# A change to a kernel

A Trainium2 kernel in raw Bass. Each change is traced through the code before it is run; then its result is given, and at the end why.

## The inputs

From the reference program:

~~~python
D_MODEL = 1024
BATCH = 1
SEQ = 1024
DEPTH = 1
DSWA_PATTERNS = ((128, 1), (512, 4), (2048, 16))
DSWA_GROUPS = 3
DSWA_HEADS = 4
DSWA_HEAD_DIM = 64
DSWA_BLOCK = 128
CONV_CH = 256
CONV_WIDTH = 31
GLA_HEADS = 4
GLA_DK = 64
GLA_DV = 128
GLA_GATE_RANK = 16
GLA_TAU = 16.0
GLA_CHUNK = 64
SB_HEADS = 4
SB_HEAD_DIM = 64
SB_BLOCK = 128
N_BRANCH = 4
D_FF = 4 * D_MODEL
NORM_EPS = 1e-6
A_QK = DSWA_GROUPS * DSWA_HEADS * DSWA_HEAD_DIM
A_OUT = DSWA_HEADS * DSWA_HEAD_DIM
C_QK = GLA_HEADS * GLA_DK
C_V = GLA_HEADS * GLA_DV
D_W = SB_HEADS * SB_HEAD_DIM
IN_SPLITS = (A_QK, A_QK, A_QK, 2 * CONV_CH, C_QK, C_QK, C_V, C_V, GLA_GATE_RANK, D_W, D_W, D_W, N_BRANCH * D_MODEL)
IN_WIDTH = sum(IN_SPLITS)
kernel_name = "hybrid_gated_parallel_mixer_block"
_drawn_inputs = setup_inputs
def setup_inputs(seed: int = 0) -> dict:
    key = jax.random.key(seed)
    ks = jax.random.split(key, 26)
    L, D = DEPTH, D_MODEL
    def nrm(k, shape, scale):
        return jax.random.normal(k, shape, jnp.float32) * scale
    def gain(k, shape):
        return 1.0 + nrm(k, shape, 0.05)
    return {
        "x": nrm(ks[0], (BATCH, SEQ, D), 1.0),
        "c": nrm(ks[1], (BATCH, D), 1.0),
        "w_ada": nrm(ks[2], (L, D, 6 * D), 0.5 * D ** -0.5),
        "b_ada": nrm(ks[3], (L, 6 * D), 0.02),
        "g_mix": gain(ks[4], (L, D)),
        "w_in": nrm(ks[5], (L, D, IN_WIDTH), D ** -0.5),
        "q_gain": gain(ks[6], (L, DSWA_HEAD_DIM)),
        "k_gain": gain(ks[7], (L, DSWA_HEAD_DIM)),
        "conv_w": nrm(ks[8], (L, CONV_WIDTH, CONV_CH), CONV_WIDTH ** -0.5),
        "conv_b": nrm(ks[9], (L, CONV_CH), 0.02),
        "conv_ln_g": gain(ks[10], (L, CONV_CH)),
        "conv_ln_b": nrm(ks[11], (L, CONV_CH), 0.02),
        "gla_w_gate": nrm(ks[12], (L, GLA_GATE_RANK, C_QK), GLA_GATE_RANK ** -0.5),
        "gla_b_gate": nrm(ks[13], (L, C_QK), 0.1),
        "gla_o_gain": gain(ks[14], (L, GLA_DV)),
        "w_br_a": nrm(ks[15], (L, A_OUT, D), A_OUT ** -0.5),
        "w_br_b": nrm(ks[16], (L, CONV_CH, D), CONV_CH ** -0.5),
        "w_br_c": nrm(ks[17], (L, C_V, D), C_V ** -0.5),
        "w_br_d": nrm(ks[18], (L, D_W, D), D_W ** -0.5),
        "w_out": nrm(ks[19], (L, D, D), D ** -0.5),
        "g_mlp": gain(ks[20], (L, D)),
        "w_up": nrm(ks[21], (L, D, D_FF), D ** -0.5),
        "w_down": nrm(ks[22], (L, D_FF, D), D_FF ** -0.5),
    }
def setup_inputs(seed=0):
    import zlib
    import numpy as np
    out = dict(_drawn_inputs(seed))
    spreads = {}
    factors = {'q_gain': 8.0,
     'k_gain': 8.0,
     'conv_b': 8.0,
     'conv_ln_g': 5.552,
     'conv_ln_b': 27.231,
     'gla_b_gate': 4.487,
     'gla_o_gain': 5.514}
    for name, (base, spread) in spreads.items():
        noise = np.random.default_rng([zlib.crc32(name.encode()), seed]).standard_normal(out[name].shape)
        drawn = base * np.exp(spread * noise) if base else spread * noise
        out[name] = __import__('jax').numpy.asarray(drawn.astype(out[name].dtype))
    for name, factor in factors.items():
        out[name] = (out[name] * factor).astype(out[name].dtype)
    return out
~~~

## The kernel

This version passes the check below. Parts that the changes do not touch are left out, as marked.

~~~python
from contextlib import ExitStack
import concourse.bass as bass
from concourse import mybir
F32 = mybir.dt.float32
F32R = mybir.dt.float32r
U8 = mybir.dt.uint8
I32 = mybir.dt.int32
ACT = mybir.ActivationFunctionType
ALU = mybir.AluOpType
AX = mybir.AxisListType
P = 128
D = 1024
S = 1024
KT = D // P
HALF = 512
NH = S // HALF
# ... lines 17 to 28 left out
V_BADA, V_GMIX, V_GMLP, V_CB, V_LNG, V_LNB, V_BG, V_OG, V_QG, V_KG, V_C = 0, 48, 56, 64, 66, 68, 70, 72, 73, 74, 75
V_ROWS = V_C + KT
# ... lines 31 to 34 left out
def sems(nc, ctx, *names):
    Kernel.in_use += [nc.alloc_semaphore(n) for n in names]
    return Kernel.in_use[-len(names):]
# ... lines 38 to 40 left out
    nc.all_engine_barrier()
def feature_tiles(ap):
    return ap.rearrange("(t p) c -> p t c", p=P)
ADA_COLS = 2
# ... lines 45 to 51 stand in the diff
    def __init__(self, nc, k, ctx, w_in):
        self.nc, self.k = nc, k
        self.w_view = w_in[0].rearrange("(t p) n -> p t n", p=P)
        self.raw = ctx.enter_context(nc.sbuf_tensor("dn_raw", [P, 2, KT, P], F32))
# ... lines 56 to 61 left out
        self.hi_ready, self.lo_ready, self.done, self.copied = (
            nc.alloc_semaphore(f"dn_{s}") for s in ("hi_ready", "lo_ready", "done", "copied"))
# ... lines 64 to 79 left out
    def at(self, own, extra, j):
        s, width = self.slot(j), self.tiles[j][1]
        return own[:, s, :, 0:width] if s < 2 else extra[:, s - 2, :, 0:width]
    def raw_at(self, j):
        return self.at(self.raw, self.raw_x if j < self.SLOTS else None, j)
    def hi_at(self, j):
        return self.at(self.hi, self.hi_x if j < self.SLOTS else None, j)
    def lo_at(self, j):
        return self.at(self.lo, self.lo_x if j < self.SLOTS else None, j)
    def load(self, sp, j):
        column, width, row = self.tiles[j]
        if j >= self.SLOTS:
            sp.wait_ge(self.lo_ready, self.before(j) + 1)
        sp.dma_start(self.raw_at(j), self.w_view[:, :, column:column + width]).then_inc(self.loaded[self.slot(j)], 16)
    def split(self, act, j):
        act.wait_ge(self.loaded[self.slot(j)], 16 if j < self.SLOTS else 16 * (j // 2))
        if j >= self.SLOTS:
            act.wait_ge(self.done, NH * (self.before(j) + 1))
        self.nc.scalar.activation(self.hi_at(j), self.raw_at(j), ACT.Copy).then_inc(self.hi_ready, 1)
    def low(self, pool, j):
        pool.wait_ge(self.hi_ready, j + 1)
        self.nc.gpsimd.tensor_tensor(self.lo_at(j), self.raw_at(j), self.hi_at(j).bitcast(F32), ALU.subtract).then_inc(self.lo_ready, 1)
    def product(self, out, j, h, t0=0, t1=KT):
        cols = slice(h * HALF, (h + 1) * HALF)
        return split_product(self.nc, out, self.hi_at(j)[:, t0:t1], self.lo_at(j)[:, t0:t1],
                             self.k.h_hi[:, t0:t1, cols], self.k.h_lo[:, t0:t1, cols], first=(t0 == 0), last=(t1 == KT))
    def half(self, pe, j, h):
        pe.wait_ge(self.lo_ready, j + 1)
        pe.wait_ge(self.copied, h + 1 if j == OPENING else NH * (j - 1) + h + 1)
        self.product(self.ps[0:self.tiles[j][1], h, :], j, h).then_inc(self.done, 1)
    def copy(self, act, j, h):
        width = self.tiles[j][1]
        act.wait_ge(self.done, NH * j + h + 1)
# ... lines 113 to 125 left out
    def pieces(self, pe, count):
        for _ in range(count):
            g, part = divmod(self.piece, 3)
            j, h = self.first_gate + g // NH, g % NH
            if part == 0:
                pe.wait_ge(self.lo_ready, j + 1)
                pe.wait_ge(self.copied, NH * (j - 1) + h + 1)
            last = self.product(self.ps[:, h, :], j, h, self.PARTS[part], self.PARTS[part + 1])
            if part == 2:
                last.then_inc(self.done, 1)
            self.piece += 1
    def serve(self, act, halves):
        while self.served < halves:
            j, h = self.first_gate + self.served // NH, self.served % NH
            self.copy(act, j, h)
            if h == 1 and j + 2 < len(self.tiles):
                self.split(act, j + 2)
# ... lines 143 to 161 left out
def stage_front(nc, k, dense, x, c, w_ada, b_ada, g_mix, g_mlp, conv_w, conv_b, ln_g, ln_b, b_gate, o_gain, q_gain, k_gain):
    PAD = CONV_WIDTH - 1
    C = CONV_CH // P
    N_TILES = dense.first_gate
    CHUNKS = [(M_SH1 + f, M_SC1 + f) for f in range(0, KT, ADA_COLS)]
    OPEN_CHUNKS = len(CHUNKS)
# ... lines 168 to 188 stand in the diff
        c_rows = ctx.enter_context(nc.sbuf_tensor("c_rows", [KT, P], F32))
        ada_sum = ctx.enter_context(nc.sbuf_tensor("ada_sum", [P, 2 * ADA_COLS * P], F32))
        ss = ctx.enter_context(nc.sbuf_tensor("fr_ss", [P, S // P], F32))
        rinv_x = ctx.enter_context(nc.sbuf_tensor("fr_rinv", [P, S // P], F32))
        base = -(-nc.sbuf_base // 64) * 64
        def at(name, offset, shape, dt=F32):
            return nc.alloc_sbuf_tensor_at(name, shape, dt, offset=base + offset)
        KB = 1024
        ada = at("ada", 0, [P, ADA_RING, KT, 2, ADA_COLS * P])
# ... lines 198 to 201 left out
        x_own = at("x_rows", 88 * KB, [P, X_OWN, D])
# ... lines 203 to 212 left out
        open_ps = ctx.enter_context(nc.psum_tensor("fr_open_ps", [P, 4, HALF], F32))
        ps_v = ctx.enter_context(nc.psum_tensor("ps_v", [P, HALF], F32))
        ps_m = ctx.enter_context(nc.psum_tensor("ps_m", [P, HALF], F32))
        ps_stat = open_ps[:, 0:2, :]
        vec_zeroed, vec_in, const_step, const_ready, vec_turned, vec_taken = sems(
            nc, ctx, "vec_zeroed", "vec_in", "const_step", "const_ready", "vec_turned", "vec_taken")
# ... lines 219 to 225 stand in the diff
             "h_hi_ready", "full_ready", "h_lo_ready")))
        padding, sig_ready, gated, tapped, mean_done, centred_ready, squared, var_done, logged, rooted, normed, scaled, swished, cv_out = sems(
            nc, ctx, *(f"cv_{s}" for s in (
                "padding", "sig_ready", "gated", "tapped", "mean_done", "centred_ready", "squared", "var_done", "logged", "rooted", "normed",
                "scaled", "swished", "out")))
        block = ctx.enter_context(nc.Block())
        TT = S // P
# ... lines 233 to 243 left out
        def x_rows(tt):
            return x_own[:, tt] if tt < X_OWN else x_lent[:, tt - X_OWN]
        def late_slot(i):
            return ada[:, i % LATE_RING // 2, :, i % 2]
# ... lines 248 to 250 left out
        def open_bank(j, h):
            return dense.ps[:, h, :] if j == 0 else open_ps[:, 2 * (j - 1) + h, :]
# ... lines 253 to 256 left out
        def _(sp):
            def load_x(tt):
                sp.dma_start(x_rows(tt), x_view[:, tt]).then_inc(x_in[tt], 16)
# ... lines 260 to 276 stand in the diff
            sp.wait_ge(vec_zeroed, 1)
            for row, src in vec[vec_first:]:
                sp.dma_start(vec_rows[row:row + src.shape[0], :], src).then_inc(vec_in, 16)
# ... lines 280 to 293 left out
            for n in range(2, OPEN_CHUNKS):
# ... lines 295 to 297 left out
            late = 0
            for j in range(dense.SLOTS, N_TILES + 2):
                dense.load(sp, j)
                if late < LATE and load_step(late) == j:
                    load_late(late)
                    late += 1
# ... lines 304 to 311 left out
        def _(pool):
            nc.gpsimd.memset(k.ident[:, :], 0.0)
            nc.gpsimd.memset(k.ones[:, :], 1.0)
            nc.gpsimd.memset(k.eps[:, :], EPS)
            nc.gpsimd.memset(k.reach[:, :], 1.0).then_inc(const_step, 1)
            pool.wait_ge(const_step, 1)
            nc.gpsimd.affine_select(out=k.ident[:, :], in_=k.ident[:, :], compare_op=ALU.not_equal, fill=1.0,
# ... lines 319 to 327 stand in the diff
        def _(act):
            def root(tt):
                act.wait_ge(x_in[tt], 16)
                nc.scalar.activation(x_square[:, :], x_rows(tt), ACT.Square, scale=D ** -0.5, accum_out=ss[:, tt:tt + 1]).then_inc(x_squared, 1)
# ... lines 332 to 334 left out
                nc.scalar.activation(rinv_x[:, tt:tt + 1], ss[:, tt:tt + 1], ACT.Ln, bias=k.eps[:, 0:1]).then_inc(x_logged, 1)
                act.wait_ge(x_logged, tt + 1)
                nc.scalar.activation(rinv_x[:, tt:tt + 1], rinv_x[:, tt:tt + 1], ACT.Exp, scale=-0.5).then_inc(x_rooted, 1)
            def take(tt):
                act.wait_ge(turned, 2 * tt + 1)
                nc.scalar.activation(xn[:, 0:4, tt * P:(tt + 1) * P], turned_view(tt, 0), ACT.Copy).then_inc(taken_act, 1)
            act.wait_ge(vec_zeroed, 1)
            act.dma_start(c_rows[:, :], c_view).then_inc(c_in, 16)
# ... lines 343 to 348 left out
            take(0)
            root(3)
            take(1)
            root(4)
            take(2)
            root(5)
            take(3)
            root(6)
            take(4)
            root(7)
# ... lines 359 to 366 stand in the diff
                    act.wait_ge(taken_act, TT)
                if f == KT // 2:
                    act.wait_ge(taken_dve, TT)
                affine = dict(scale=k.scale1[:, f:f + 1], bias=k.mod[:, M_SH1 + f:M_SH1 + f + 1])
# ... lines 371 to 381 stand in the diff
                    act.wait_ge(dense.done, NH * j + h + 1)
                    nc.scalar.activation(padded[:, j, PAD + h * HALF:PAD + (h + 1) * HALF], open_bank(j, h), ACT.Copy).then_inc(dense.copied, 1)
            dense.split(act, dense.SLOTS)
            dense.split(act, dense.SLOTS + 1)
            for j in range(C, 2 * C):
                for h in range(NH):
                    act.wait_ge(dense.done, NH * j + h + 1)
                    src = open_bank(j, h) if j < OPENING else dense.ps[:, h, :]
                    nc.scalar.activation(sg[:, j - C, h * HALF:(h + 1) * HALF], src, ACT.Sigmoid).then_inc(dense.copied, 1)
            for j in range(2 * C, N_TILES):
                dense.copy(act, j, 0)
                if j < N_TILES - 1:
                    dense.copy(act, j, 1)
                    dense.split(act, j + 2)
# ... lines 396 to 405 left out
                    for c in range(C):
                        act.wait_ge(scaled, c + 1)
                        nc.scalar.activation(sq[:, c, :], centred[:, c, :], ACT.Sigmoid).then_inc(swished, 1)
# ... lines 409 to 418 stand in the diff
                for q in range(2):
                    for a in range(4):
                        f = 4 * q + a
# ... lines 422 to 457 stand in the diff
                        last = nc.tensor.matmul(ps_stat[:, h, :], k.ones[:, :], values[:, c, h * HALF:(h + 1) * HALF], start=(c == 0), stop=(c == C - 1))
                last.then_inc(done, 1)
            pe.wait_ge(const_ready, 2)
            turn(0)
            pe.wait_ge(c_in, 16)
            nc.tensor.transpose(ps_v[:, 0:KT], c_rows[:, :], k.ident[0:KT, 0:KT]).then_inc(c_turned, 1)
            turn(1)
# ... lines 465 to 492 stand in the diff
                for h in range(NH):
                    dense.half(pe, j, h)
                if late < LATE and sum_after(late) == j:
                    sum_chunk(OPEN_CHUNKS + late)
                    late += 1
# ... lines 498 to 504 left out
        def _(dve):
            def scale_rows(tt):
                dve.wait_ge(x_rooted, tt + 1)
                nc.vector.tensor_scalar(x_rows(tt), x_rows(tt), rinv_x[:, tt:tt + 1], None, ALU.mult).then_inc(x_scaled, 1)
            def take(tt):
                dve.wait_ge(turned, 2 * tt + 2)
                nc.vector.tensor_copy(xn[:, 4:8, tt * P:(tt + 1) * P], turned_view(tt, 1)).then_inc(taken_dve, 1)
# ... lines 512 to 541 stand in the diff
                last.then_inc(mod_ready, 1)
            def scale_columns(n):
                f = CHUNKS[n][0] - M_SH1
                dve.wait_ge(mod_ready, n + 1)
                nc.vector.scalar_tensor_tensor(out=k.scale1[:, f:f + ADA_COLS], in0=k.mod[:, M_SC1 + f:M_SC1 + f + ADA_COLS], scalar=1.0,
                                               in1=k.cols[:, V_GMIX + f:V_GMIX + f + ADA_COLS], op0=ALU.add, op1=ALU.mult).then_inc(scale_ready, 1)
            def low_weights(j):
                dve.wait_ge(dense.hi_ready, j + 1)
                nc.vector.tensor_tensor(dense.lo_at(j), dense.raw_at(j), dense.hi_at(j).bitcast(F32), ALU.subtract).then_inc(dense.lo_ready, 1)
            def low(f):
                dve.wait_ge(full_ready, f + 1)
                dve.wait_ge(h_hi_ready, f + 1)
                nc.vector.tensor_tensor(k.h_lo[:, f, :], hf[:, f % 2], k.h_hi[:, f, :].bitcast(F32), ALU.subtract).then_inc(h_lo_ready, 1)
            def tap(j):
                for c in range(C):
                    if j == 0:
                        ins = nc.vector.tensor_scalar(acc[:, c, :], padded[:, c, 0:S], k.taps[:, c, 0:1],
                                                      k.cols[:, V_CB + c:V_CB + c + 1], ALU.mult, ALU.add)
# ... lines 560 to 562 left out
                                                             in1=acc[:, c, :], op0=ALU.mult, op1=ALU.add)
                    ins.then_inc(tapped, 1)
            nc.vector.memset(vec_rows[:, :], 0.0).then_inc(vec_zeroed, 1)
            for a in range(2):
# ... lines 567 to 596 stand in the diff
                    scale_columns(n)
# ... lines 598 to 610 stand in the diff
            dve.wait_ge(dense.copied, NH * 2 * C)
            nc.vector.tensor_tensor(padded[:, :, PAD:PAD + S], padded[:, :, PAD:PAD + S], sg[:, :, :], ALU.mult).then_inc(gated, 1)
            dve.wait_ge(gated, 1)
            dve.wait_ge(padding, 1)
            for i in range(LATE):
                if i >= 1:
                    chain(OPEN_CHUNKS + i)
                for j in range(TAPS_EACH * i, min(TAPS_EACH * (i + 1), CONV_WIDTH)):
                    tap(j)
                modulation(OPEN_CHUNKS + i)
# ... lines 621 to 629 left out
            for c in range(C):
                dve.wait_ge(normed, c + 1)
                nc.vector.tensor_scalar(centred[:, c, :], acc[:, c, :], k.cols[:, V_LNG + c:V_LNG + c + 1],
                                        k.cols[:, V_LNB + c:V_LNB + c + 1], ALU.mult, ALU.add).then_inc(scaled, 1)
# ... lines 634 to 636 left out
def split_product(nc, out, w_hi, w_lo, x_hi, x_lo, first=True, last=True, reopened=False):
    tiles = w_hi.shape[1]
    for t in range(tiles):
        begin, end = first and t == 0, last and t == tiles - 1
# ... lines 641 to 645 left out
NB = D_FF // (BF * P)
TT = S // P
def stage_close(nc, k, dense, w_br, x, w_out, w_up, w_down, out):
# ... lines 649 to 656 left out
    with ExitStack() as ctx:
        def at(name, kb, shape, dt=F32):
# ... lines 659 to 676 left out
        x1 = at("tl_x1", 172, [P, TT, D])
        h_hi = [at("tl_h0_hi", 156, [P, KT, HALF], F32R), at("tl_h1_hi", 0, [P, KT, HALF], F32R)]
        h_lo = [at("tl_h0_lo", 116, [P, KT, HALF], F32R), at("tl_h1_lo", 16, [P, KT, HALF], F32R)]
# ... lines 680 to 682 left out
        slot_hi = [at(f"tl_slot_hi{i}", kb, [P, 4, P], F32R) for i, kb in enumerate(SLOT_KB)]
        slot_lo = [at(f"tl_slot_lo{i}", kb + 2, [P, 4, P], F32R) for i, kb in enumerate(SLOT_KB)]
        unit = [at(f"tl_unit{i}", kb, [P, 4, P]) for i, kb in enumerate((64, 66, 68, 70, 88, 90, 56, 58, 60, 62))]
        unit_sum = [at("tl_unit_sum1", 88, [P, 4, P]), at("tl_unit_sum2", 90, [P, 4, P])]
        t_hi = [at(f"tl_t_hi{i}", kb, [P, 4, HALF], F32R) for i, kb in enumerate((72, 92, 108, 140))]
        t_lo = [at(f"tl_t_lo{i}", kb, [P, 4, HALF], F32R) for i, kb in enumerate((80, 100, 132, 148))]
        t_full = [at(f"tl_t_full{i}", kb, [P, 4, HALF]) for i, kb in enumerate((80, 100, 132, 148))]
# ... lines 690 to 694 left out
        ring_hi = [at(f"tl_ring_hi{i}", kb, [P, HALF], F32R) for i, kb in enumerate(RING_KB)]
        ring_lo = [at(f"tl_ring_lo{i}", kb + 2, [P, HALF], F32R) for i, kb in enumerate(RING_KB)]
        raw_hidden = [at(f"tl_raw_hidden{i}", kb, [P, HALF]) for i, kb in enumerate((64, 66, 68))]
# ... lines 698 to 700 left out
        y_in = sems(nc, ctx, *(f"mg_y_in{t}" for t in range(Y_TILES)))
        b_in = sems(nc, ctx, "mg_b_in0", "mg_b_in1")
        g_in = sems(nc, ctx, *(f"mg_in{t}" for t in range(LOGIT_RING)))
        (y_hi_ready, y_lo_ready, b_hi_ready, b_lo_ready, y_done, gate_ready, gated, used) = sems(
            nc, ctx, "mg_y_hi_ready", "mg_y_lo_ready", "mg_b_hi_ready", "mg_b_lo_ready", "mg_y_done", "mg_gate_ready", "mg_gated", "mg_used")
        raw_in = sems(nc, ctx, "tl_raw_in0", "tl_raw_in1")
        rest_in = sems(nc, ctx, *(f"tl_raw_row_in{t}" for t in range(REST, KT)))
        x_in = sems(nc, ctx, *(f"tl_x_in{t}" for t in range(TT)))
        unit_in = sems(nc, ctx, *(f"tl_unit_in{i}" for i in range(len(unit))))
        (diag_ready, gain_done, gain_ready, scaled, hi_ready, lo_ready, mj_hi_ready, mj_lo_ready, out_done, evicted, squared, logged, rooted, normed,
         turned, weighted, shifted, h_hi_ready, h_lo_ready, t_step, t_hi_ready, t_lo_ready, unit_summed, slot_hi_ready, slot_lo_ready,
         up_done, taken, relu_ready, first_read, hidden_summed, sums_stored, gain_saved) = sems(
# ... lines 713 to 717 left out
        combined = sems(nc, ctx, *(f"tl_combined{n}" for n in range(1, 6)))
        clipped = sems(nc, ctx, *(f"tl_clipped{q}" for q in range(4)))
        quad_ready = sems(nc, ctx, *(f"tl_quad_ready{q}" for q in range(4)))
        quads_stored = sems(nc, ctx, "tl_quads_stored0", "tl_quads_stored1")
        hidden_in = sems(nc, ctx, *(f"tl_hidden_in{i}" for i in range(3)))
        down_in = sems(nc, ctx, *(f"tl_down_in{i}" for i in range(8)))
        gain_in = sems(nc, ctx, "tl_gain_in0", "tl_gain_in1")
        (ring_hi_ready, ring_lo_ready, turned_down, bank_done, step_done, kept_ready, kept_used, even_read, odd_read, evict_step, summed, out_stored) = sems(
# ... lines 726 to 740 left out
        DOWN = [(A11, W11), (A12, W21), (S2, W11), (S3, W12), (S1, W11), (S4, W22), (A22, W21)]
# ... lines 742 to 848 left out
        def _(sp):
# ... lines 850 to 865 left out
            def load_logits(m):
                if 1 <= m <= GATE_RING:
                    sp.wait_ge(y_lo_ready, Y_TILES - GATE_RING + m)
                elif m == LOGIT_RING - 1:
                    sp.wait_ge(dense.done, NH * len(dense.tiles))
# ... lines 871 to 875 left out
            def load(t):
                if 2 <= t < REST:
                    sp.wait_ge(lo_ready, t - 1)
                sp.dma_start(raw_at(t), w_out[0, t * P:(t + 1) * P, :]).then_inc(rest_in[t - REST] if t >= REST else raw_in[t % 2], 16)
            def load_unit(kind, b, key):
# ... lines 881 to 884 left out
                if kind == "plain" and b == 0:
                    sp.wait_ge(lo_ready, REST)
# ... lines 887 to 979 left out
            for tt in range(TT):
                if tt == 0:
                    sp.wait_ge(lo_ready, REST + 1)
                if tt == 1:
                    sp.wait_ge(lo_ready, REST + 2)
                if tt == 2:
                    sp.wait_ge(lo_ready, REST + 3)
                    sp.wait_ge(used, M)
                if tt == 6:
                    sp.wait_ge(lo_ready, KT)
# ... lines 990 to 1021 left out
            sp.wait_ge(out_stored, 16 * NH * TT)
        @block.scalar
        def _(act):
# ... lines 1025 to 1035 left out
            def split(t):
                wait_raw(act, t)
                act.wait_ge(scaled, t + 1)
                if t >= 2:
                    act.wait_ge(y_done, M - 4 + t // 2)
                nc.scalar.activation(row(row_hi, t), raw_at(t), ACT.Copy).then_inc(hi_ready, 1)
# ... lines 1042 to 1071 left out
            def high(tt):
                act.wait_ge(shifted, tt + 1)
                if tt == 4:
                    act.wait_ge(mj_lo_ready, KT + TT - 2)
                nc.scalar.activation(h_hi[tt // 4][:, :, tt % 4 * P:(tt % 4 + 1) * P], turned_tile(tt), ACT.Copy).then_inc(h_hi_ready, 1)
            def finish(b, f, h):
                q = 2 * f + h
                own = square[b % 2][:, f, h, :]
                if b < PLAIN:
                    act.wait_ge(up_done, 4 * b + (QUADS.index((f, h)) if b == 0 else q) + 1)
                    if b == 0:
                        act.wait_ge(turned, TT)
                    nc.scalar.activation(own, bank_of(b, q), ACT.Relu).then_inc(relu_ready, 1)
                    act.wait_ge(relu_ready, 4 * b + (QUADS.index((f, h)) if b == 0 else q) + 1)
                else:
                    if q == 0:
# ... lines 1088 to 1090 left out
                        nc.scalar.activation(own, bank_of(b, 0), ACT.Relu).then_inc(clipped[0], 1)
                    else:
                        act.wait_ge(combined[{1: 3, 2: 4, 3: 2}[q]], nth(b))
                        nc.scalar.activation(own, own, ACT.Relu).then_inc(clipped[q], 1)
                    act.wait_ge(clipped[q], nth(b))
                nc.scalar.activation(own, own, ACT.Square).then_inc(quad_ready[q], 1)
# ... lines 1097 to 1226 left out
        def _(pe):
# ... lines 1228 to 1247 left out
            def out_tile(tt, c, t0, t1):
                slot = tt % 2
                for t in range(t0, t1):
                    cols = slice(c * HALF, (c + 1) * HALF)
                    last = split_product(nc, pair(slot)[:, c, :], mj_hi[:, slot, t:t + 1, :], mj_lo[:, slot, t:t + 1, :],
                                         row(row_hi, t)[:, cols].unsqueeze(1), row(row_lo, t)[:, cols].unsqueeze(1),
                                         first=(t == 0), last=(t == KT - 1))
                return last
            def turn(tt):
                pe.wait_ge(normed, tt + 1)
                tokens = scaled_tokens(tt)
# ... lines 1259 to 1263 left out
            def plain(f, kh, h, b):
                j = PLACE["plain", b, (f, kh)]
                pe.wait_ge(slot_lo_ready, j + 1)
                if b == 0:
                    pe.wait_ge(h_lo_ready, 4 * (h + 1))
                    pe.wait_ge(evicted, NH * (TT - 1 + f))
                else:
                    pe.wait_ge(h_lo_ready, TT)
                return split_product(nc, bank_of(b, 2 * f + h), slot_hi[slot(j)], slot_lo[slot(j)], tokens_of(h_hi, h, kh), tokens_of(h_lo, h, kh),
                                     first=(kh == 0), last=(kh == 1))
# ... lines 1274 to 1316 left out
            def down(n, tt):
                i, t = n // NB, n % NB
                cols = slice(tt * P, (tt + 1) * P)
# ... lines 1320 to 1339 left out
            for t in range(KT):
                pe.wait_ge(mj_lo_ready, t + 1)
                pe.wait_ge(lo_ready, t + 1)
# ... lines 1343 to 1379 left out
        def _(dve):
# ... lines 1381 to 1396 left out
            def low_row(t):
                dve.wait_ge(hi_ready, t + 1)
# ... lines 1399 to 1403 left out
            def scale_rows(t):
                wait_raw(dve, t)
                nc.vector.tensor_tensor(raw_at(t), raw_at(t), gain1[:, :], ALU.mult).then_inc(scaled, 1)
# ... lines 1407 to 1436 left out
            def evict(tt):
                dve.wait_ge(x_in[tt], 16)
                for c in range(NH):
                    cols = slice(c * HALF, (c + 1) * HALF)
# ... lines 1441 to 1486 left out
            def combine(b, n):
                u2 = first_product[b % 2][:, :]
                own = square[b % 2]
# ... lines 1490 to 1547 left out
            def low_cell(n):
                dve.wait_ge(ring_hi_ready, 2 * n + 2)
                r, own = (2 * n + 1) % 9, cell(DOWN[n // NB][1], n % NB)
# ... lines 1551 to 1556 left out
            def evict_down(i, tt, part):
                rows = [x1[:, tt + 4 * h, c * HALF:(c + 1) * HALF] for h, c in ((0, 0), (0, 1), (1, 0), (1, 1))]
                own, product = down_bank(i, tt), gated_product[tt % 2][:, :]
# ... lines 1560 to 1725 left out
UNIT_STEP = (1, 4, 8)
A_HEADS = 4
# ... lines 1728 to 1747 left out
def stage_window(nc, k, dense):
    UNITS = [(g, u) for g in (2, 1, 0) for u in range(8)]
# ... lines 1750 to 1757 left out
    TT = S // P
    HE = A_HEADS * E
# ... lines 1760 to 1765 left out
    with ExitStack() as ctx:
        base = -(-nc.sbuf_base // 64) * 64
        def at(name, kb, shape, dt=F32):
# ... lines 1769 to 1789 left out
        part = at("wa_part", 32, [P, 2, TT, ROW])
        yT = qk[:, 4:6, :]
        own = qk[:, 6:8, :].rearrange("p t s -> p (t s)").rearrange("p (t c) -> p t c", c=HE)
# ... lines 1793 to 1822 left out
        def _(sp):
# ... lines 1824 to 1828 left out
            def load_qk(m):
                g, which = PAIRS_IN[m]
                row = ((R_AK if which else R_AQ) + 2 * g) * P
                first = tile_of(g, which, 0)
# ... lines 1833 to 1845 left out
            for n, (g, u) in enumerate(UNITS):
# ... lines 1847 to 1851 left out
                if n < LAST:
                    sp.wait_ge(o_copied, n + 1)
                    sp.wait_ge(exped, A_HEADS * (n + 1))
                    tokens = k.window[2 - g].rearrange("(m r) c -> r m c", r=UNIT_STEP[g])
                    stream, first = ((0, u * P), (u // 2, (u % 2) * P), (u, 0))[g]
# ... lines 1857 to 1866 left out
        def _(act):
# ... lines 1868 to 1890 left out
            for n in range(N + 2):
                if n in WEIGHED:
                    rank_weights(*WEIGHED[n])
                if n >= 2:
# ... lines 1895 to 1898 left out
                    cols = A_HEADS * key_tiles(*UNITS[m])
# ... lines 1900 to 1909 left out
        def _(pe):
            def sums(t):
# ... lines 1912 to 1916 left out
                for h in range(NH):
                    cols = slice(h * HALF, (h + 1) * HALF)
# ... lines 1919 to 1943 left out
            def turn(n):
                kt = key_tiles(*UNITS[n])
# ... lines 1946 to 1952 left out
            def values(n):
                kt = key_tiles(*UNITS[n])
# ... lines 1955 to 1976 left out
            for t in range(len(TILES)):
                if t in (0, 1, 3):
                    first = 4 * (t - t // 3)
# ... lines 1980 to 2137 left out
def stage_gla(nc, k, w_gate, dense):
# ... lines 2139 to 2143 left out
    with ExitStack() as ctx:
# ... lines 2145 to 2147 left out
        def at(name, kb, shape, dt=F32):
# ... lines 2149 to 2178 left out
        bank = ctx.enter_context(nc.psum_tensor("gl_bank", [P, 6, HALF], F32))
# ... lines 2180 to 2202 left out
        def _(sp):
# ... lines 2204 to 2217 left out
            for m, row in enumerate((R_AQ + 4, R_AK + 4, R_AQ + 2, R_AK + 2)):
                first = (8, 10, 4, 6)[m]
# ... lines 2220 to 2409 left out
        def _(dve):
# ... lines 2411 to 2425 left out
            def take(j, m):
                n = j * PAIRS + m
                dve.wait_ge(scored, n + 1)
                if n >= 4:
                    dve.wait_ge(taken, n - 3)
                nc.vector.copy_predicated(att[:, m].rearrange("p r (x t) -> p (r x) t", t=P),
                                          mask[:, j:j + 1, :].to_broadcast([P, 8, P]),
                                          bank[:, 2 * (n % 3):2 * (n % 3) + 2, :].rearrange("p r (x t) -> p (r x) t", t=P)).then_inc(taken, 1)
# ... lines 2434 to 2497 left out
def stage_stick(nc, k, dense):
# ... lines 2499 to 2501 left out
    with ExitStack() as ctx:
# ... lines 2503 to 2505 left out
        qk = ctx.enter_context(nc.sbuf_tensor("sb_qk", [P, 4, S], F32))
# ... lines 2507 to 2527 left out
        def cols(n):
# ... lines 2529 to 2533 left out
        def opens(n):
            Q, j, a = STEPS[n]
            return a == 4 * Q + 3
        def closes(n):
# ... lines 2538 to 2626 left out
        def _(dve):
# ... lines 2628 to 2653 left out
            def take(s):
                dve.wait_ge(o_done, [n for n in range(N) if segment(n) == s][-1] + 1)
                Q, j = s // 2, s % 2
                nc.vector.tensor_copy(yT[:, j, Q * HALF:(Q + 1) * HALF], ps_o[:, s % 2, :]).then_inc(o_copied, 1)
# ... lines 2658 to 2675 left out
        def _(act):
# ... lines 2677 to 2695 left out
            def weights(n):
                c = cols(n)
                act.wait_ge(arg_ready, n + 1)
                nc.scalar.activation(w[:, n % 3, :, c], w[:, n % 3, :, c], ACT.Exp).then_inc(w_ready, 1)
# ... lines 2700 to 2736 left out
def build(nc, a, out):
# ... lines 2738 to 2741 left out
    k.window = nc.dram_tensor("window", (2, S, ROW), F32, kind="Internal").ap()
# ... lines 2743 to 2745 left out
    with ExitStack() as ctx:
        def sb(name, shape, dt=F32):
            return ctx.enter_context(nc.sbuf_tensor(name, shape, dt))
        k.ident = sb("ident", [P, P])
        k.ones = sb("ones", [P, P])
        k.headsum = sb("headsum", [P, P])
        k.reach = sb("reach", [P, P])
        k.cols = sb("cols", [P, P])
# ... lines 2754 to 2760 left out
        with ExitStack() as front:
            k.h_hi = front.enter_context(nc.sbuf_tensor("h_hi", [P, KT, S], F32R))
            k.h_lo = front.enter_context(nc.sbuf_tensor("h_lo", [P, KT, S], F32R))
# ... lines 2764 to 2793 left out
~~~

## The check

Each version is built for the chip and then run in the instruction-level simulator with its race detector on. The run must end, and the outputs must be finite and agree with the reference within bounds. A version can fail by a data race, a semaphore race, a deadlock, NaN or inf, wrong values, a read of memory that it has not written, or a refusal by the build. The simulator fills memory that was never written with NaN and refuses most reads of bytes that still belong to an earlier tile.

## Change 1, to the kernel above

~~~diff
--- before.py
+++ after.py
@@ -45,7 +45,6 @@
 ADA_RING = 2
 LATE_RING = 4
 X_OWN = 4
-X_ON_POOL = 5
 OPENING = 3
 class Dense:
     SLOTS = 4
@@ -168,21 +167,12 @@
     CHUNKS += [(m,) for m in range(M_GT1, N_MOD, ADA_COLS)]
     LATE = len(CHUNKS) - OPEN_CHUNKS
     PART = KT // 2
-    DIRECT = ((1, 0), (1, 1))
     TAPS_EACH = 2
     MEAN_AFTER, SQUARE_AFTER, VAR_AFTER, SWISH_AFTER = 32, 33, 35, 36
     def load_step(i):
         return dense.SLOTS + 3 * i // 2
     def sum_after(i):
         return load_step(i) + 2
-    def direct_until(n):
-        return sum(1 for chunk, part in DIRECT if chunk <= n)
-    def chained(n):
-        return [kt for kt in range(KT) if (n, kt // PART) not in DIRECT]
-    def steps_until(n):
-        return sum(len(chained(i)) for i in range(n + 1))
-    def sums_until(n):
-        return sum(1 for i in range(n + 1) if chained(i))
     with ExitStack() as ctx:
         vec_rows = ctx.enter_context(nc.sbuf_tensor("vec_rows", [P, P], F32))
         convw_rows = ctx.enter_context(nc.sbuf_tensor("convw_rows", [31, 2 * P], F32))
@@ -219,7 +209,7 @@
         x_in = sems(nc, ctx, *(f"x_in{s}" for s in range(S // P)))
         ada_in = sems(nc, ctx, *(f"ada_in{s}_{p}" for s in range(ADA_RING) for p in range(2)))
         late_in = sems(nc, ctx, *(f"ada_late_in{s}" for s in range(LATE_RING)))
-        c_in, c_turned, c_taken, ada_direct, x_pooled = sems(nc, ctx, "c_in", "c_turned", "c_taken", "ada_direct", "x_pooled")
+        c_in, c_turned, c_taken = sems(nc, ctx, "c_in", "c_turned", "c_taken")
         (ada_step, ada_done, mod_ready, scale_ready, x_squared, x_logged, x_rooted, x_scaled, turned, taken_act, taken_dve, h_hi_ready, full_ready,
          h_lo_ready) = sems(nc, ctx, *(f"fr_{s}" for s in (
              "ada_step", "ada_done", "mod_ready", "scale_ready", "x_squared", "x_logged", "x_rooted", "x_scaled", "turned", "taken_act", "taken_dve",
@@ -260,17 +250,15 @@
             def load_chunk(n, part):
                 slot, rows = n % ADA_RING, slice(part * PART, (part + 1) * PART)
                 if n >= ADA_RING and part == 0:
-                    sp.wait_ge(ada_direct, direct_until(n - ADA_RING))
-                    if chained(n - ADA_RING):
-                        sp.wait_ge(ada_step, steps_until(n - ADA_RING))
+                    sp.wait_ge(ada_step, KT * (n - ADA_RING + 1))
                 for i, m in enumerate(CHUNKS[n]):
                     sp.dma_start(ada[:, slot, rows, i], ada_view[:, rows, m * P:(m + ADA_COLS) * P]).then_inc(ada_in[2 * slot + part], 16)
             def load_late(i):
                 m, = CHUNKS[OPEN_CHUNKS + i]
                 if i < LATE_RING:
-                    sp.wait_ge(ada_step, steps_until(OPEN_CHUNKS - ADA_RING + i // 2))
+                    sp.wait_ge(ada_step, KT * (OPEN_CHUNKS - ADA_RING + i // 2 + 1))
                 else:
-                    sp.wait_ge(ada_step, steps_until(OPEN_CHUNKS + i - LATE_RING))
+                    sp.wait_ge(ada_step, KT * (OPEN_CHUNKS + i - LATE_RING + 1))
                 sp.dma_start(late_slot(i), ada_view[:, :, m * P:(m + ADA_COLS) * P]).then_inc(late_in[i % LATE_RING], 16)
             for tt in range(5):
                 load_x(tt)
@@ -319,9 +307,6 @@
                                     base=0, pattern=[[-1, P]], channel_multiplier=1).then_inc(const_ready, 1)
             nc.gpsimd.affine_select(out=k.reach[:, :], in_=k.reach[:, :], compare_op=ALU.is_ge, fill=0.0,
                                     base=0, pattern=[[-1, P]], channel_multiplier=1).then_inc(const_ready, 1)
-            for tt in range(1, X_ON_POOL + 1):
-                pool.wait_ge(x_rooted, tt + 1)
-                nc.gpsimd.tensor_scalar(x_rows(tt), x_rows(tt), rinv_x[:, tt:tt + 1], None, ALU.mult).then_inc(x_pooled, 1)
             for j in range(OPENING, N_TILES + 1):
                 dense.low(pool, j)
         @block.scalar
@@ -359,8 +344,8 @@
             take(5)
             dense.split(act, 0)
             take(6)
+            take(7)
             dense.split(act, 1)
-            take(7)
             for f in range(KT):
                 act.wait_ge(scale_ready, f // ADA_COLS + 1)
                 if f == 0:
@@ -371,11 +356,11 @@
                 if f == 0:
                     act.wait_ge(turned, 2 * TT)
                 nc.scalar.activation(k.h_hi[:, f, :], xn[:, f, :], ACT.Identity, **affine).then_inc(h_hi_ready, 1)
+                if f == 0:
+                    dense.split(act, 2)
                 if f >= 2:
                     act.wait_ge(h_lo_ready, f - 1)
                 nc.scalar.activation(hf[:, f % 2], xn[:, f, :], ACT.Identity, **affine).then_inc(full_ready, 1)
-                if f == 0:
-                    dense.split(act, 2)
             dense.split(act, OPENING)
             for j in range(C):
                 for h in range(NH):
@@ -409,10 +394,7 @@
         @block.tensor
         def _(pe):
             def turn(tt):
-                if 1 <= tt <= X_ON_POOL:
-                    pe.wait_ge(x_pooled, tt)
-                else:
-                    pe.wait_ge(x_scaled, tt - X_ON_POOL + 1 if tt > X_ON_POOL else 1)
+                pe.wait_ge(x_scaled, tt + 1)
                 if tt >= 3:
                     pe.wait_ge(taken_act, tt - 2)
                     pe.wait_ge(taken_dve, tt - 2)
@@ -422,36 +404,29 @@
                         last = nc.tensor.transpose(turn_bank(tt, q)[:, a * P:(a + 1) * P], x_rows(tt)[:, f * P:(f + 1) * P], k.ident[:, :])
                     last.then_inc(turned, 1)
             def sum_chunk(n):
-                pe.wait_ge(ada_step, steps_until(n))
-                alone = len(chained(n)) == KT
+                pe.wait_ge(ada_step, KT * (n + 1))
                 if n >= 1:
                     pe.wait_ge(mod_ready, n)
                 for i, first in enumerate(CHUNKS[n]):
                     for m in range(ADA_COLS):
                         at = (i * ADA_COLS + m) * P
-                        last = nc.tensor.matmul(ps_m[:, first + m:first + m + 1], ada_sum[:, at:at + P], k.ones[:, 0:1], start=alone, stop=(alone or at == (len(CHUNKS[n]) * ADA_COLS - 1) * P))
+                        last = nc.tensor.matmul(ps_m[:, first + m:first + m + 1], ada_sum[:, at:at + P], k.ones[:, 0:1], start=True, stop=True)
                 last.then_inc(ada_done, 1)
-            def direct(n, part):
-                pe.wait_ge(ada_in[2 * (n % ADA_RING) + part], 32 * (n // ADA_RING + 1))
-                if n >= 1:
-                    pe.wait_ge(mod_ready, n)
-                closes = not chained(n)
-                for i, first in enumerate(CHUNKS[n]):
-                    for m in range(ADA_COLS):
-                        for kt in range(part * PART, (part + 1) * PART):
-                            opens = part == 0 and i == 0 and m == 0 and kt == 0
-                            last = nc.tensor.matmul(ps_m[:, first + m:first + m + 1], ada[:, n % ADA_RING, kt, i, m * P:(m + 1) * P],
-                                                    k.cols[:, V_C + kt:V_C + kt + 1], start=opens, stop=(closes and kt == KT - 1 and m == ADA_COLS - 1 and i == len(CHUNKS[n]) - 1))
-                last.then_inc(ada_direct, 1)
             def opening(f):
+                def terms(weights, tokens, first=False):
+                    for j in range(OPENING):
+                        if f == 0:
+                            pe.wait_ge(dense.hi_ready if first else dense.lo_ready, j + 1)
+                        for h in range(NH):
+                            last = nc.tensor.matmul(open_bank(j, h), weights(j)[:, f, :], tokens[:, f, h * HALF:(h + 1) * HALF],
+                                                    start=(f == 0 and first), stop=(f == KT - 1 and tokens is k.h_lo))
+                            if f == KT - 1 and tokens is k.h_lo:
+                                last.then_inc(dense.done, 1)
+                pe.wait_ge(h_hi_ready, f + 1)
+                terms(dense.hi_at, k.h_hi, first=True)
+                terms(dense.lo_at, k.h_hi)
                 pe.wait_ge(h_lo_ready, f + 1)
-                for j in range(OPENING):
-                    if f == 0:
-                        pe.wait_ge(dense.lo_ready, j + 1)
-                    for h in range(NH):
-                        last = dense.product(open_bank(j, h), j, h, f, f + 1)
-                        if f == KT - 1:
-                            last.then_inc(dense.done, 1)
+                terms(dense.hi_at, k.h_lo)
             def statistic(values, done):
                 for c in range(C):
                     for h in range(NH):
@@ -465,28 +440,19 @@
             turn(2)
             turn(3)
             pe.wait_ge(c_taken, 1)
-            if (0, 0) in DIRECT:
-                direct(0, 0)
             turn(4)
             pe.wait_ge(vec_in, 16 * n_vec)
             nc.tensor.transpose(ps_v[:, 0:P], vec_rows[:, :], k.ident[:, :])
             for c2 in range(2):
                 last = nc.tensor.transpose(ps_v[:, P + 32 * c2:P + 32 * c2 + 31], convw_rows[:, c2 * P:(c2 + 1) * P], k.ident[0:31, 0:31])
             last.then_inc(vec_turned, 1)
-            if (0, 1) in DIRECT:
-                direct(0, 1)
             turn(5)
-            if chained(0):
-                sum_chunk(0)
+            sum_chunk(0)
             turn(6)
             turn(7)
-            if (1, 0) in DIRECT:
-                direct(1, 0)
             for f in range(KT):
                 opening(f)
-                if f == 0 and (1, 1) in DIRECT:
-                    direct(1, 1)
-                elif f % 2 == 0 and f // 2 + 1 < OPEN_CHUNKS:
+                if f % 2 == 0 and f // 2 + 1 < OPEN_CHUNKS:
                     sum_chunk(f // 2 + 1)
             late = 0
             for j in range(OPENING, N_TILES):
@@ -512,30 +478,24 @@
             def chain(n, first=0, last=KT):
                 width = len(CHUNKS[n]) * ADA_COLS * P
                 late = n - OPEN_CHUNKS
-                own = chained(n)
-                for at, kt in enumerate(own):
-                    if not first <= kt < last:
-                        continue
-                    if kt == own[0] and late >= 0:
-                        dve.wait_ge(late_in[late % LATE_RING], 16 * (late // LATE_RING + 1))
-                    if late < 0 and (kt == own[0] or kt == PART):
+                if first == 0 and late >= 0:
+                    dve.wait_ge(late_in[late % LATE_RING], 16 * (late // LATE_RING + 1))
+                if first == 0 and n >= 1:
+                    dve.wait_ge(ada_done, n)
+                for kt in range(first, last):
+                    if late < 0 and kt % PART == 0:
                         dve.wait_ge(ada_in[2 * (n % ADA_RING) + kt // PART], 32 * (n // ADA_RING + 1))
-                    if kt == own[0] and sums_until(n) > 1:
-                        dve.wait_ge(ada_done, sums_until(n) - 1)
                     ck = k.cols[:, V_C + kt:V_C + kt + 1]
                     total = ada_sum[:, 0:width]
                     part = late_slot(late)[:, kt] if late >= 0 else ada[:, n % ADA_RING, kt].rearrange("p i c -> p (i c)")
-                    if kt == own[0]:
+                    if kt == 0:
                         ins = nc.vector.tensor_scalar(total, part, ck, None, ALU.mult)
                     else:
-                        dve.wait_ge(ada_step, steps_until(n) - len(own) + at)
+                        dve.wait_ge(ada_step, n * KT + kt)
                         ins = nc.vector.scalar_tensor_tensor(out=total, in0=part, scalar=ck, in1=total, op0=ALU.mult, op1=ALU.add)
                     ins.then_inc(ada_step, 1)
             def modulation(n):
-                if chained(n):
-                    dve.wait_ge(ada_done, sums_until(n))
-                else:
-                    dve.wait_ge(ada_direct, direct_until(n))
+                dve.wait_ge(ada_done, n + 1)
                 for m in CHUNKS[n]:
                     last = nc.vector.tensor_tensor(k.mod[:, m:m + ADA_COLS], ps_m[:, m:m + ADA_COLS], k.cols[:, V_BADA + m:V_BADA + m + ADA_COLS],
                                                    ALU.add)
@@ -567,30 +527,36 @@
                 for b in range(2):
                     nc.vector.memset(k.headsum[64 * a:64 * a + 64, 64 * b:64 * b + 64], 1.0 if a == b else 0.0)
             scale_rows(0)
+            scale_rows(1)
+            scale_rows(2)
             dve.wait_ge(c_turned, 1)
             nc.vector.tensor_copy(k.cols[:, V_C:V_C + KT], ps_v[:, 0:KT]).then_inc(c_taken, 1)
             dve.wait_ge(c_taken, 1)
             take(0)
+            scale_rows(3)
             take(1)
-            chain(0, 0, 1)
             take(2)
-            chain(0, 1, 3)
+            scale_rows(4)
+            chain(0, 0, 2)
             take(3)
-            chain(0, 3, KT)
+            chain(0, 2, 4)
+            scale_rows(5)
             take(4)
-            scale_rows(6)
             dve.wait_ge(vec_turned, 1)
             nc.vector.tensor_copy(k.cols[:, 0:V_C], ps_v[:, 0:V_C]).then_inc(vec_taken, 1)
             nc.vector.tensor_copy(k.taps[:, :, :], ps_v[:, P:P + 64].rearrange("p (c j) -> p c j", c=2)[:, :, 0:31]).then_inc(vec_taken, 1)
             dve.wait_ge(vec_taken, 2)
+            chain(0, 4, KT)
+            scale_rows(6)
+            take(5)
             scale_rows(7)
-            take(5)
+            take(6)
             modulation(0)
             scale_columns(0)
-            take(6)
+            low_weights(0)
             take(7)
-            low_weights(0)
             low_weights(1)
+            low_weights(2)
             for n in range(OPEN_CHUNKS):
                 if n >= 1:
                     modulation(n)
@@ -598,13 +564,11 @@
                     if n + 1 < OPEN_CHUNKS:
                         chain(n + 1, 0, 3)
                 low(ADA_COLS * n)
-                if n == 0:
-                    low_weights(2)
                 if n + 1 < OPEN_CHUNKS:
-                    chain(n + 1, 0 if n == 0 else 3, 6 if n == 0 else 5)
+                    chain(n + 1, 0 if n == 0 else 3, 5)
                 low(ADA_COLS * n + 1)
                 if n + 1 < OPEN_CHUNKS:
-                    chain(n + 1, 6 if n == 0 else 5, KT)
+                    chain(n + 1, 5, KT)
             dve.wait_ge(turned, 2 * TT)
             nc.vector.memset(padded[:, :, 0:PAD], 0.0).then_inc(padding, 1)
             chain(OPEN_CHUNKS)
~~~

### Trace

1. Hunks in order.
 - `X_ON_POOL`, `DIRECT` and the counting helpers go.
 - Semaphores `ada_direct` and `x_pooled` go.
 - `load_chunk` and `load_late` wait on `ada_step` in multiples of KT=8.
 - Pool loses its five row scalings.
 - ScalarE: `take(7)` moves before `dense.split(act, 1)`; `split(act, 2)` moves between the h_hi and hf activations of f=0.
 - PE: `turn` waits `x_scaled`; `sum_chunk` uses start/stop True; `direct` goes; `opening` is regrouped into three `terms` passes over six banks.
 - VectorE: `chain` and `modulation` count anew; all `scale_rows` run here; `low_weights(0)` precedes `take(7)`; `low_weights(2)` precedes the chunk loop.

2. Counts of `ada_step`. Each chain adds 8. For n=0 the parts are (0,2), (2,4), (4,8); kt=2 waits 2, kt=4 waits 4. For n=1 the parts are (0,5), (5,8): kt=1 waits 9. For n=2 they are (0,3), (3,5), (5,8). `load_chunk(2,0)` waits 8, the end of chunk 0. `load_late(0)` waits KT*(4-2+0+1)=24, the end of chunk 2, whose slot is 0. `load_late(2)` waits 32, chunk 3. `load_late(4)` waits 8*(4+4-4+1)=40, late chunk 0. These agree.

3. Reuse of `ada_sum`. `if first == 0 and n >= 1: dve.wait_ge(ada_done, n)` holds chain(1) until sum_chunk(0) is done. `ada_in` waits fall at kt=0 and kt=4 with value 32*(n//2+1), two DMAs of 16 per part. For late chunks the first call has first=0, so `late_in` is waited. Closed.

4. `ps_m` with start=True on every column. Could one start clear bits another column still needs? Each column is one matmul into its own column, so nothing accumulates; the Trainium skill's PSUM page says only bits are cleared, not data. PE against VectorE in that bank: `pe.wait_ge(mod_ready, n)` follows the previous modulation, and modulation waits `ada_done` n+1. Closed.

5. Row scaling. `scale_rows` runs 0 to 7 in order on VectorE, so x_scaled = tt+1 means row tt. The removed Pool block carried only x_rooted waits, which `scale_rows` makes itself. Pool's remaining work is `dense.low` from j=3.

6. Is there a cycle in the new VectorE order? scale 0, 1, 2 need root(0..2), of which the lines before `take(0)` on ScalarE are left out. `scale_rows(3)` needs root(3), behind ScalarE take(0), which needs turn(0) only. `take(2)` needs turn(2), x_scaled 3: already issued. `take(3)` needs turn(3): x_scaled 4 and taken 1: met. `take(4)` needs turn(4): x_scaled 5, taken 2. `chain(0,4,KT)` comes before sum_chunk(0), which follows turn(5) with x_scaled 6 and taken 3. scale 6 needs root(6), behind ScalarE take(3). turn(7) needs x_scaled 8 and taken 5. `modulation(0)` follows sum_chunk(0). `low_weights(0)` needs split(0), behind ScalarE take(5). `low_weights(2)` needs split(2), after h_hi f=0, which needs scale_ready 1, already given. No cycle on the printed lines.

7. `lo_ready` has two producers. VectorE gives 1 to 3, Pool gives 4 onward after hi_ready 4. split(3) stands after ScalarE's f loop, which waits h_lo_ready 6, later than low_weights(2). Ordered.

8. The opening sums. start is true only for f=0 in the hi*h_hi pass, one per bank; all six banks take that pass before later terms. stop and `dense.done` fall at f=7 in the h_lo pass, six increments in order j, h. Good: done = 2j+h+1 matches the consumers.

9. When may PE first write those six banks? `turn` reuses slots after three: `pe.wait_ge(taken_dve, tt - 2)`, with two banks per turn. `turn_bank` itself is left out. PSUM holds eight banks: open_ps 4, ps_v, ps_m, and dense.ps 2. ps_m holds the modulation sums and ps_v the vectors, so three slots of two banks can be only open_ps and dense.ps, which are exactly open_bank(0..2, 0..1). So turn(7) leaves a half in one of the opening banks, read by VectorE's `take(7)`: `turned_view(7, 1)`.

10. What orders that read before the opening matmul? PE's opening(0) now starts with `pe.wait_ge(h_hi_ready, f + 1)` and then `dense.hi_ready` j+1. The first lo_ready wait comes only after all six first-pass matmuls, and the h_lo_ready wait later still.
 h_hi_ready 1 comes from ScalarE after scale_ready 1, taken_act 8 and turned 16. scale_ready 1 comes from `scale_columns(0)`. On VectorE the sequence is `take(6)`, `modulation(0)`, `scale_columns(0)`, `low_weights(0)`, `take(7)`: the signal precedes take(7).
 ScalarE's `act.wait_ge(taken_dve, TT)` stands under `if f == KT // 2`, so it guards f=4 and not f=0.

11. Could hi_ready carry the missing order? hi_ready 1, 2, 3 come from split(0), split(1), split(2). All are ScalarE instructions that wait on loads; none waits on taken_dve at that point. turn(7) itself waits only taken_dve 5. Between turn(7) and opening(0) PE now has no other wait, since the removed `direct(1, 0)` block held one on mod_ready. Nothing makes PE observe taken_dve 8.

12. Was it closed before? The old `opening` began with `pe.wait_ge(h_lo_ready, f + 1)`; `low(0)` stands after take(7) on VectorE, so its increment covered the read. Moving that wait behind two passes removes the cover. The remaining take, number 6, precedes scale_columns(0) and is covered.

13. Effect. Matmul with start=True into the bank, at j=0, 1 or 2 depending on the slot of tt=7, is unordered with VectorE's copy out of the same bank and partitions. The Trainium skill's PSUM page says TensorE writing and VectorE reading one bank × quadrant collide, and gives the rule to semaphore-guard PSUM by bank × quadrant. In time, low_weights(0) covers KT*P = 1024 elements before take(7), while ScalarE may already run h_hi f=0 and split(2), so the overlap is near.

14. Others, briefly. split(2) and low_weights(2) come after turned 16 by ScalarE's wait, so lent rows are no longer read. low_weights(0) ahead of take(7) writes lo slot 0; its placement is left out and not judged. The ranked fault is step 10: an unordered PE write against a VectorE PSUM read. The forecast is a data race at the first opening pass.

Verdict before the run: it fails with a data race (chance of passing: 8 in 100).

### Result

The version failed with a data race.

~~~text
PsumBankConflict: PSUM bank conflict (core 0): PE WRITE(fr_open_ps) and the earlier DVE READ(fr_open_ps) both use PSUM bank 3, partitions 0-31, and nothing orders them: the earlier instruction is DVE instruction #36 and engine PE is only synchronized with DVE instructions through #34.
Prior Instruction I-3329 : DVE TensorCopy wait:S[fr_turned]>=16 out=[dt.float32@xn_53_set+4992:[[8192, 128], [1024, 4], [1, 128]]] in=[dt.float32@fr_open_ps_set+512:[[2048, 128], [1, 512]]]  update:S[fr_taken_dve]++1
Current Instruction I-1029 :  PE Matmult out=[dt.float32@fr_open_ps_set+512:[[2048, 128], [1, 512]]] in=[dt.float32r@h_hi_set+512:[[8192, 128], [1, 512]], dt.float32r@dn_hi_set+1024:[[2048, 128], [1, 128]]] start_tensor_calc=True stop_tensor_calc=False tile_size=(128, 128) tile_position=(0, 0) 
~~~

## Trying a fix

Step 10 found it: DVE #36, waiting `fr_turned` 16, is `take(7)`; PE's start=True matmul into `open_bank(1, 1)` knows DVE only through #34. PE needs `taken_dve` TT before `opening(0)`; waiting there keeps the new pass order and VectorE's order.

~~~diff
--- before.py
+++ after.py
@@ -451,4 +451,5 @@
             turn(6)
             turn(7)
+            pe.wait_ge(taken_dve, TT)
             for f in range(KT):
                 opening(f)
~~~

Only VectorE's takes raise `taken_dve`, so 8 includes `take(7)`; ScalarE's halves are already covered through `h_hi_ready`. No cycle arises: `take(7)` needs `turn(7)`, `sum_chunk(0)` and `split(0)`, none of which needs an opening matmul. The remaining risk is a second fault behind the first, most likely in left-out buffer placements touched by the earlier `low_weights(0)` or `split(act, 2)`. A pass is expected. Chance of passing: 88 in 100.

The patched version passed the check.

The run confirms that the wait orders the copy before the opening matmuls and that no second fault shows; the patched version was not run on a chip. The patch cures the fault and keeps the change. It also holds the three matmuls ahead of `open_bank(1, 1)`, giving up any overlap with `take(7)`, which writes none of their banks and reads none of them. Moving `take(7)` above `scale_columns(0)` would order it too, through `h_hi_ready`; no run tested that.

## Why change 1 failed

TensorE may rewrite a bank and quadrant of PSUM that another engine reads only after a signal raised by that engine's last read or behind it. `h_hi_ready` descends from `scale_columns(0)`, which precedes that read on VectorE; the former opening wait, `h_lo_ready`, came from `low(0)`, which follows it.

A chip would be exposed to harm (not run): the Trainium skill's PSUM page says a TensorE write and a VectorE read of one bank and quadrant at once raise PSUM_COLLISION, with wrong data read. The copy could also read matmul output instead of the transpose.

The trace in hindsight. Step 10, with step 11 excluding `hi_ready`, decided it, and both hold. Step 9 rested on the left-out `turn_bank` and `turned_view`, deducing the banks from the eight available; the message confirms `fr_open_ps` for tt=7. Step 13 left the index open as "j=0, 1 or 2"; the message fixes j=1, h=1. Step 6 took the left-out lines before ScalarE's `take(0)` on trust, and step 14 left the placement of `lo` slot 0 unjudged; the patched version keeps both orders and passes, so the simulator raises no objection to either. The trace named no second fault, and the run showed none.

To carry over. When a matmul's wait is swapped for an earlier-available semaphore, check that every other engine's last access to that PSUM bank and quadrant is still ordered before the matmul, through the new signal or through another wait, since the old wait may have covered it by position alone.
